# A change to a kernel

A Trainium2 kernel in Tile for eight cores. Each change is traced through the code before it is run; then its result is given, and at the end why.

## The inputs

From the reference program:

~~~python
D_MODEL = 1024
BATCH = 1
SEQ = 1024
DEPTH = 1
CHUNK = 64
N_MIXERS = 4
EPS = 1e-6
D_FF = 2816
NEG_INF = -1e30
HGRN_HEADS = 8
HGRN_HEAD_DIM = D_MODEL // HGRN_HEADS
GLA_HEADS = 4
GLA_KEY_DIM = D_MODEL // 2
GLA_VALUE_DIM = D_MODEL
GLA_HEAD_K = GLA_KEY_DIM // GLA_HEADS
GLA_HEAD_V = GLA_VALUE_DIM // GLA_HEADS
GLA_GATE_RANK = 16
GLA_GATE_NORMALIZER = 16.0
ATTN_HEADS = 16
ATTN_HEAD_DIM = D_MODEL // ATTN_HEADS
LEFT_CHUNKS = 8
BAND = (LEFT_CHUNKS + 1) * CHUNK
REL_CLIP = 2 * CHUNK
N_REL = REL_CLIP + CHUNK
LRU_WIDTH = D_MODEL
LRU_HEADS = 4
LRU_BLOCK = LRU_WIDTH // LRU_HEADS
CONV_WIDTH = 4
LRU_C = 8.0
kernel_name = 'hybrid_chunk_causal_encoder'
_drawn_inputs = setup_float32
def setup_float32(seed: int = 0) -> dict:
    key = jax.random.key(0)
    keys = iter(jax.random.split(key, 32))
    def normal(shape, scale):
        return scale * jax.random.normal(next(keys), shape, jnp.float32)
    n_a, n_b, n_c, n_d = [len(range(m, DEPTH, N_MIXERS)) for m in range(N_MIXERS)]
    d = D_MODEL
    a0 = jax.random.uniform(next(keys), (n_d, LRU_WIDTH), jnp.float32, minval=0.9, maxval=0.999)
    return {
        'x': normal((BATCH, SEQ, d), 1.0),
        'ffn_w_gate_up': normal((DEPTH, 2, d, 2 * D_FF), d ** -0.5),
        'ffn_w_down': normal((DEPTH, 2, D_FF, d), D_FF ** -0.5),
        'norm_gains': 1.0 + normal((DEPTH, 3, d), 0.02),
        'final_norm_gain': 1.0 + normal((d,), 0.02),
        'hgrn_w_in': normal((n_a, d, 4 * d), d ** -0.5),
        'hgrn_lower_bound_logits': normal((DEPTH + 1, d), 0.5),
        'hgrn_norm_gain': 1.0 + normal((n_a, HGRN_HEAD_DIM), 0.02),
        'hgrn_w_out': normal((n_a, d, d), d ** -0.5),
        'gla_w_in': normal((n_b, d, 2 * GLA_KEY_DIM + 2 * GLA_VALUE_DIM), d ** -0.5),
        'gla_w_gate_down': normal((n_b, d, GLA_GATE_RANK), d ** -0.5),
        'gla_w_gate_up': normal((n_b, GLA_GATE_RANK, GLA_KEY_DIM), GLA_GATE_RANK ** -0.5),
        'gla_gate_bias': normal((n_b, GLA_KEY_DIM), 0.1),
        'gla_norm_gain': 1.0 + normal((n_b, GLA_HEAD_V), 0.02),
        'gla_w_out': normal((n_b, GLA_VALUE_DIM, d), GLA_VALUE_DIM ** -0.5),
        'attn_w_qkv': normal((n_c, d, 3 * d), d ** -0.5),
        'attn_rel_bias': normal((n_c, ATTN_HEADS, N_REL), 0.1),
        'attn_w_out': normal((n_c, d, d), d ** -0.5),
        'lru_w_in': normal((n_d, d, 2 * LRU_WIDTH), d ** -0.5),
        'lru_conv_w': normal((n_d, CONV_WIDTH, LRU_WIDTH), CONV_WIDTH ** -0.5),
        'lru_conv_b': normal((n_d, LRU_WIDTH), 0.02),
        'lru_w_a': normal((n_d, LRU_HEADS, LRU_BLOCK, LRU_BLOCK), LRU_BLOCK ** -0.5),
        'lru_b_a': normal((n_d, LRU_WIDTH), 0.02),
        'lru_w_x': normal((n_d, LRU_HEADS, LRU_BLOCK, LRU_BLOCK), LRU_BLOCK ** -0.5),
        'lru_b_x': normal((n_d, LRU_WIDTH), 0.02),
        'lru_lambda': jnp.log(a0) - jnp.log1p(-a0),
        'lru_w_out': normal((n_d, LRU_WIDTH, d), LRU_WIDTH ** -0.5),
    }
def setup_float32(seed=0):
    import zlib
    import numpy as np
    out = dict(_drawn_inputs(seed))
    spreads = {}
    factors = {'norm_gains': 3.004, 'final_norm_gain': 2.703, 'hgrn_norm_gain': 5.301}
    for name, (base, spread) in spreads.items():
        noise = np.random.default_rng([zlib.crc32(name.encode()), seed]).standard_normal(out[name].shape)
        drawn = base * np.exp(spread * noise) if base else spread * noise
        out[name] = __import__('jax').numpy.asarray(drawn.astype(out[name].dtype))
    for name, factor in factors.items():
        out[name] = (out[name] * factor).astype(out[name].dtype)
    return out
def setup_inputs():
    return {k: jnp.asarray(v).astype(jnp.bfloat16) for k, v in setup_float32(0).items()}
~~~

## The kernel

This version passes the check below.

~~~python
import numpy as np
import concourse.bass as bass
from concourse import mybir
from concourse.kernels.custom_comms.operand import DstId, remote_transfer
from concourse.libnrt import CoreAddress, get_dma_mask_from_physical, logical_to_physical_core_id
BF = mybir.dt.bfloat16
F32 = mybir.dt.float32
I32 = mybir.dt.int32
U8 = mybir.dt.uint8
ALU = mybir.AluOpType
ACT = mybir.ActivationFunctionType
D = 1024
DFF = 2816
TS = [256, 256, 256, 256]
BASE = [sum(TS[:i]) for i in range(len(TS))]
TM = max(TS)
NB = len(TS)
OFF = [b // 8 for b in BASE]
EPS = 1e-6
QH = DFF // 4
MAGIC = 0x5F3759DF
RS = -0.3125
MXB = 1024 // TM
TB = TM // 8
PK = 128 // TB
NCM = TM // 128
def input_shard_spec():
    return {"ffn_w_down": (None, None, ("core_b", "hbm"), None)}
def _tables():
    s = np.arange(32)[:, None]
    t = np.arange(32)[None, :]
    masks = [(s == t)]
    for lev in range(5):
        h = 1 << lev
        masks.append(((s // h) % 2 == 0) & (t // h == s // h + 1))
    p = np.arange(128)
    comb = (p[:, None] % TB == p[None, :] % TB).astype(np.float32)
    tab = np.concatenate([np.eye(128), np.tile(masks[0], (4, 1)), comb], axis=1).astype(np.float32)
    return tab, np.concatenate([np.tile(x, (4, 4)) for x in masks[1:]], axis=1).astype(np.uint8)
class Flow:
    def __init__(self):
        self.t, self.tasks, self.ev = 0.0, [], {}
    def add(self, prio, gen):
        self.tasks.append([prio, len(self.tasks), 0.0, None, gen])
    def set(self, name, delay=0.0):
        self.ev[name] = self.t + delay
    def run(self):
        while self.tasks:
            best, soon = None, None
            for k in self.tasks:
                at = k[2]
                if k[3] is not None:
                    if k[3] not in self.ev:
                        continue
                    at = max(at, self.ev[k[3]])
                if at <= self.t + 1e-9:
                    if best is None or (k[0], k[1]) < (best[0], best[1]):
                        best = k
                elif soon is None or at < soon:
                    soon = at
            if best is None:
                assert soon is not None, [k[3] for k in self.tasks]
                self.t = soon
                continue
            try:
                w = next(best[4])
                if isinstance(w, tuple):
                    best[0] = w[0]
                elif isinstance(w, str):
                    best[3] = w
                else:
                    best[3], best[2] = None, self.t + (w or 0.0)
            except StopIteration:
                self.tasks.remove(best)
def kernel(tc, ins, outs):
    nc = tc.nc
    G = [list(range(8))]
    x = ins["x"][0]
    wgu = ins["ffn_w_gate_up"][0]
    wdn = ins["ffn_w_down"][0]
    gains = ins["norm_gains"][0]
    w_in = ins["hgrn_w_in"][0]
    w_out = ins["hgrn_w_out"][0]
    lbl = ins["hgrn_lower_bound_logits"]
    hng = ins["hgrn_norm_gain"]
    fng = ins["final_norm_gain"]
    out = outs[0][0]
    tab, lev = [nc.inline_tensor(t, name=n) for t, n in zip(_tables(), ("tab", "lev"))]
    pid = nc.partition_id([mybir.EngineType.SP])
    qi = pid % 4
    gi = pid // 4
    sp = nc.sync
    fl = Flow()
    last_mm = [None]
    def mm(o, lhsT, rhs, start, stop, **kw):
        last_mm[0] = nc.tensor.matmul(o, lhsT=lhsT, rhs=rhs, start=start, stop=stop, **kw)
        fl.t += max(int(np.prod(rhs.shape[1:])), 48) / 1950.0
    def tr(o, i, idn):
        nc.tensor.transpose(o, i, idn)
        fl.t += 0.066
    with (
        tc.sbuf_pool(name="const", bufs=1) as cp,
        tc.sbuf_pool(name="w", bufs=1) as wp,
        tc.sbuf_pool(name="act8", bufs=2) as a8,
        tc.sbuf_pool(name="mid", bufs=2) as md,
        tc.sbuf_pool(name="mx", bufs=MXB) as mx,
        tc.psum_pool(name="pmm", bufs=3) as pmm,
        tc.psum_pool(name="pmix", bufs=2) as pmix,
        tc.psum_pool(name="ptp", bufs=3) as ptp,
    ):
        def rsqrt(r, t, shape, add=None):
            p, n = shape
            y = md.tile([128, n], F32, name=f"ny{n}")[0:p, :]
            a = md.tile([128, n], F32, name=f"na{n}")[0:p, :]
            if add is not None:
                u = md.tile([128, n], F32, name=f"nt{n}")[0:p, :]
                nc.vector.tensor_scalar(u, t, add, None, ALU.add)
                t = u
            nc.vector.tensor_scalar(a.bitcast(I32), t.bitcast(I32), 1, None, ALU.arith_shift_right)
            nc.vector.tensor_scalar(y.bitcast(I32), a.bitcast(I32), -1.0, float(MAGIC), ALU.mult, ALU.add)
            if n == 1:
                nc.vector.scalar_tensor_tensor(a, y, t, y, ALU.mult, ALU.mult)
            else:
                nc.vector.tensor_tensor(a, y, y, ALU.mult)
                nc.vector.tensor_tensor(a, a, t, ALU.mult)
            w = md.tile([128, n], F32, name=f"nw{n}")[0:p, :]
            nc.vector.scalar_tensor_tensor(w, a, -4.2, a, ALU.add, ALU.mult)
            nc.vector.scalar_tensor_tensor(w, w, 7.0, a, ALU.add, ALU.mult)
            nc.vector.scalar_tensor_tensor(r, w, -7.0, y, ALU.add, ALU.mult)
        xs = [wp.tile([128, 2048], BF, name=f"xs{i}", tag=f"xs{i}") for i in range(2)]
        xtile = {}
        n = 0
        for b in range(NB):
            v = x[BASE[b]:BASE[b] + TS[b], :].rearrange("(t g) d -> t g d", g=2)
            for i in range(TS[b] // 256):
                xtile[b, i] = (xs[n // 2][:, n % 2 * D:n % 2 * D + D], v[i * 128:(i + 1) * 128, bass.ds(gi, 1), :])
                n += 1
        def load_x(b, i, q):
            dst, src = xtile[b, i]
            return q.dma_start(out=dst, in_=src[:, 0, :])
        wf = {}
        for f in range(2):
            wa = wp.tile([128, 8, 768], BF, name=f"wa{f}")
            wb = wp.tile([128, 8, 640], BF, name=f"wb{f}")
            wd = wp.tile([128, 6, D], BF, name=f"wd{f}")
            wf[f] = (wa, wb, wd)
        def ffn_loads(f):
            wa, wb, wd = wf[f]
            def cols(dst, lo, n, hf):
                return dst, wgu[f].rearrange("(k p) n -> p k n", p=128)[:, :, bass.ds(qi * QH + (hf * DFF + lo), n)]
            gu = [cols(wa[:, :, 0:320], 0, 320, 0), cols(wb[:, :, 0:256], 0, 256, 1),
                  cols(wb[:, :, 256:640], 320, 384, 0), cols(wa[:, :, 320:768], 256, 448, 1)]
            dn = [(wd[:, c:c + n, :], wdn[f][lo:lo + n * 128, :].rearrange("(c p) n -> p c n", p=128))
                  for c, n, lo in ((0, 2, 0), (2, 2, 320), (4, 1, 576))]
            dn += [(wd[64 * h:64 * h + 64, 5, 0:512], wdn[f][256:320, h * 512:h * 512 + 512]) for h in range(2)]
            return gu, dn
        def wcol(f, c, hf):
            wa, wb, _ = wf[f]
            if c == 5:
                return wa[:, :, 256:384]
            t, o = ((wa, 0), (wb, 0))[hf] if c < 2 else ((wb, 0), (wa, 128))[hf]
            return t[:, :, o + c * 128:o + c * 128 + 128]
        xk = list(xtile)
        load_x(*xk[0], sp)
        gp = nc.gpsimd
        tabf = cp.tile([128, 288], F32, name="tabf")
        mdiag, comb = tabf[:, 128:160], tabf[:, 160:288]
        mlev = cp.tile([128, 5, 4, 32], U8, name="mlev")
        nc.scalar.dma_start(out=tabf[:, 0:128], in_=tab[:, 0:128])
        gu0, dn0 = ffn_loads(0)
        nc.scalar.dma_start(out=dn0[2][0], in_=dn0[2][1])
        rows = cp.tile([32, 128], BF, name="rows")
        nc.vector.memset(rows[:], 0.0)
        nc.scalar.dma_start(out=rows[24:25, :], in_=hng[:, :])
        nc.scalar.dma_start(out=rows[0:24, :], in_=gains.rearrange("a (k p) -> (a k) p", p=128))
        rows2 = cp.tile([2, 128], BF, name="rows2")
        gf = cp.tile([128, D // PK], BF, name="gf")
        for q in range(PK):
            gp.dma_start(gf[q * TB:(q + 1) * TB, :], fng[q * (D // PK):(q + 1) * (D // PK)].unsqueeze(0).to_broadcast([TB, D // PK]))
        gff = cp.tile([128, D // PK], F32, name="gff")
        for dst, src in gu0[0:4]:
            sp.dma_start(out=dst, in_=src)
        load_x(*xk[1], sp)
        for dst, src in dn0[:2] + dn0[3:]:
            sp.dma_start(out=dst, in_=src)
        sp.dma_start(out=rows2[:], in_=lbl[:, bass.ds(pid * 128, 128)])
        xown = cp.tile([128, D], BF, name="xown")
        for b in range(NB):
            n = TS[b] // 8
            sp.dma_start(out=xown[OFF[b]:OFF[b] + n, :], in_=x[bass.ds(pid * n + BASE[b], n), :])
        chain = [load_x(*k, sp) for k in xk[2:4]]
        sp.dma_start(out=tabf[:, 128:288], in_=tab[:, 128:288])
        sp.dma_start(out=mlev[:].rearrange("p l c t -> p (l c t)"), in_=lev[:, :])
        win_t = wp.tile([128, 4096], BF, name="win", tag="win")
        win = win_t[:].rearrange("p (k n) -> p k n", k=8)
        wo, wo_t = [], []
        for hf in range(2):
            t = wp.tile([128, 4096], BF, name=f"wo{hf}", tag=f"wo{hf}")
            wo_t.append(t)
            wo.append(t[:].rearrange("p (h n) -> p h n", h=8))
        SYNC = mybir.DependencyInfo(mybir.DependencyClass.Sync, mybir.DependencyReason.DATA)
        def late_loads():
            yield 0
            gu1, dn1 = ffn_loads(1)
            jobs = [(win[:, :, j * 128:(j + 1) * 128],
                     w_in.rearrange("(k p) n -> p k n", p=128)[:, :, bass.ds(pid * 128 + j * D, 128)], 4) for j in (1, 0, 2, 3)]
            jobs += [(wo[hf], w_out.rearrange("(h p) n -> p h n", p=128)[:, :, hf * 512:(hf + 1) * 512], 2) for hf in range(2)]
            jobs += [(dst, src, 4 if dst.shape[2] < 300 else 2) for dst, src in gu1]
            jobs += [(dst, src, 1) for dst, src in dn1[:3]]
            jobs = [(dst[:, k:k + n, :], src[:, k:k + n, :]) for dst, src, n in jobs for k in range(0, dst.shape[1], n)] + dn1[3:]
            for dst, src in jobs:
                i = sp.dma_start(out=dst, in_=src)
                tc.add_manual_dep(i.ins, chain[-2].ins.name, SYNC)
                chain.append(i)
        ident = cp.tile([128, 128], BF, name="ident")
        nc.vector.tensor_copy(ident[:], tabf[:, 0:128])
        half = cp.tile([128, 128], BF, name="half")
        nc.vector.tensor_scalar(half[:], tabf[:, 0:128], 0.5, None, ALU.mult)
        ones = cp.tile([128, 128], BF, name="ones")
        nc.vector.memset(ones[:], 1.0)
        epsr = cp.tile([128, TB], BF, name="epsr")
        ehi = float((np.array([D * EPS / 64], np.float32).view(np.uint32) & np.uint32(0xFFFF0000)).view(np.float32)[0])
        nc.vector.memset(epsr[0:64, :], ehi)
        nc.vector.memset(epsr[64:128, :], D * EPS / 64 - ehi)
        warm = cp.tile([128, 1], F32, name="warm")
        epsd = cp.tile([128, 1], F32, name="epsd")
        nc.vector.memset(epsd[:], RS * RS * D * EPS)
        nc.scalar.activation(warm[:], ones[:, 0:1], ACT.Silu)
        gt = cp.tile([128, 32], F32, name="gt")
        lbt = cp.tile([128, 8], F32, name="lbt")
        fa, fb, na, nb1 = (lbt[:, i:i + 1] for i in (2, 3, 4, 5))
        amat = []
        for b in range(MXB):
            a = cp.tile([128, NCM, 128], BF, name=f"amat{b}")
            gp.memset(a[:], 0.0)
            amat.append(a)
        gp.tensor_scalar(gff[:], gf[:], float(np.sqrt(D) * RS), None, ALU.mult)
        xTo = cp.tile([128, 8, 128], BF, name="xTo")
        def warmup():
            p = pmm.tile([128, 512], F32, name="pw", tag="mm")
            for i in range(72):
                if i == 50:
                    consts0()
                nc.tensor.matmul(p[:, 0:128], lhsT=ones[:], rhs=ones[:], start=True, stop=True)
            yield 0
        def consts0():
            rp = ptp.tile([128, 32], BF, name="rp", tag="tp")
            tr(rp[:], rows[:], ident[0:32, 0:32])
            nc.vector.tensor_scalar(gt[:, 0:24], rp[:, 0:24], float(np.sqrt(D) * RS), None, ALU.mult)
            nc.vector.tensor_scalar(gt[:, 28:29], rp[:, 24:25], float(np.sqrt(128.0) * RS), None, ALU.mult)
        def consts():
            yield "gu00"
            yield 4.2
            rp = ptp.tile([128, 2], BF, name="rp2", tag="tp")
            tr(rp[:], rows2[:], ident[0:2, 0:2])
            nc.vector.tensor_copy(gt[:, 24:26], rp[:])
            nc.vector.tensor_tensor(lbt[:, 0:1], gt[:, 24:25], gt[:, 25:26], ALU.subtract)
            nc.scalar.activation(lbt[:, 1:2], lbt[:, 0:1], ACT.Tanh, scale=0.5)
            nc.vector.tensor_scalar(lbt[:, 2:3], lbt[:, 1:2], -0.25, 0.25, ALU.mult, ALU.add)
            nc.vector.tensor_scalar(lbt[:, 3:4], lbt[:, 1:2], 0.25, 0.75, ALU.mult, ALU.add)
            nc.vector.tensor_scalar(lbt[:, 4:5], lbt[:, 1:2], 0.25, -0.25, ALU.mult, ALU.add)
            nc.vector.tensor_scalar(lbt[:, 5:6], lbt[:, 1:2], -0.25, 0.25, ALU.mult, ALU.add)
            tp = ptp.tile([128, 8, 128], BF, name="tpo", tag="tp")
            for k in range(8):
                tr(tp[:, k, :], xown[:, k * 128:(k + 1) * 128], ident[:])
            nc.scalar.copy(xTo[:, 0:4, :], tp[:, 0:4, :])
            nc.vector.tensor_copy(xTo[:, 4:8, :], tp[:, 4:8, :])
        hT_of, recv_of = {}, {}
        def xprep(b):
            th = TS[b] // 2
            if b:
                yield f"gu0{b - 1}" if b == 1 else f"mid0{b - 1}"
            hp = a8.tile([128, 4 * TM], BF, name="hT", tag="hT")
            hT = hp[:, 0:8 * th].rearrange("p (k t) -> p k t", k=8)
            hT_of[0, b] = lambda k: hT[:, k, :]
            for i in range(th // 128):
                t = xtile[b, i][0]
                st = md.tile([128, 2], F32, name="st", bufs=4)
                sq = md.tile([128, D], BF, name="sq", bufs=1)
                i_sq = nc.scalar.activation(sq[:], t, ACT.Square, accum_out=st[:, 0:1])
                if b > 1:
                    tc.add_manual_dep(i_sq.ins, last_mm[0].ins.name, SYNC)
                rsqrt(st[:, 1:2], st[:, 0:1], (128, 1), D * EPS)
                xn = md.tile([128, D], BF, name="xn")
                nc.vector.tensor_scalar(xn[:], t, st[:, 1:2], None, ALU.mult)
                yield (4.0, 1.6, 4.2, 4.2)[b]
                dst = hT[:, :, i * 128:(i + 1) * 128]
                tps = []
                for u in range(2):
                    tp = ptp.tile([128, 4, 128], BF, name="tpx", tag="tp")
                    tps.append(tp)
                    for k in range(4):
                        tr(tp[:, k, :], xn[:, (4 * u + k) * 128:(4 * u + k + 1) * 128], ident[:])
                nc.vector.tensor_tensor(dst[:, 0:4, :], tps[0][:], gt[:, 0:4].unsqueeze(2).to_broadcast([128, 4, 128]), ALU.mult)
                for k in range(4):
                    nc.scalar.activation(dst[:, 4 + k, :], tps[1][:, k, :], ACT.Copy, scale=gt[:, 4 + k:5 + k])
            fl.set(f"hT{b}", 0.5)
        hids = []
        for i in range(2):
            h = cp.tile([128, 6, TM // 2], BF, name=f"hid{i}")
            nc.vector.memset(h[0:64, 5, :], 0.0)
            hids.append(h)
        nhid = [0]
        def ffn(f, b, j=None):
            th = TS[b] // 2
            yield f"hT{b}" if f == 0 else f"h2{b}"
            hT = hT_of[f, b]
            bj, end = b, b == NB - 1 and j != 0
            if j is not None:
                th, bj, whole = th // 2, f"{b}{'ab'[j]}", hT
                hT = lambda k: whole(k)[:, :, j * (th // 8):(j + 1) * (th // 8)]
            wd = wf[f][2]
            hid = hids[nhid[0] % 2]
            nhid[0] += 1
            late = f == 0 and b == 0
            c = 0
            while c < 6:
                n = 3 if late and c == 2 else 1
                if n > 1:
                    pg, pu = [pmm.tile([128, 4, 128], F32, name="pgu", tag="mm") for _ in range(2)]
                else:
                    p = pmm.tile([128, 2, 256], F32, name="pgu", tag="mm")
                    pg, pu = p[:, 0:1, :], p[:, 1:2, :]
                for hf in range(2 if c < 5 else 1):
                    for i in range(n):
                        for k in range(8):
                            mm((pu if hf else pg)[:, i, 0:th], wcol(f, c + i, hf)[:, k], hT(k), k == 0, k == 7)
                        if c + i < 5 and (hf, i) != (1, n - 1):
                            yield 0
                sg = md.tile([128, 3, 128], BF, name="sg")
                if c < 5:
                    nc.scalar.activation(sg[:, 0:n, 0:th], pg[:, 0:n, 0:th], ACT.Silu)
                    nc.vector.tensor_tensor(hid[:, c:c + n, 0:th], sg[:, 0:n, 0:th], pu[:, 0:n, 0:th], ALU.mult)
                else:
                    nc.scalar.activation(sg[64:128, 0, 0:th], pg[0:64, 0, 0:th], ACT.Silu)
                    nc.vector.tensor_tensor(hid[64:128, c, 0:th], sg[64:128, 0, 0:th], pg[64:128, 0, 0:th], ALU.mult)
                    nc.vector.tensor_copy(hid[0:64, c, 0:th], hid[64:128, c, 0:th])
                c += n
                if c == 3:
                    fl.set(f"mid{f}{b}")
                if c == 6 and f == 1 and end:
                    nc.scalar.activation(warm[64:128, :], sg[64:128, 0, 0:1], ACT.Sqrt, scale=0.0, bias=epsd[64:128, :])
                yield 0
            fl.set(f"gu{f}{bj}")
            part_t = a8.tile([128, 4 * TM], BF, name="part", tag="part")
            part = part_t[:, 0:8 * th].rearrange("p (s d t) -> p s d t", s=8, d=8)
            pds = {}
            if not late:
                yield (3.1,)
                yield 0.3
            steps = [(0, (0, 1)), (0, (2, 3)), (0, (4,)), (None, (5,)), (1, (0, 1)), (1, (2, 3)), (1, (4,))]
            if late:
                steps = [(0, (0, 1)), (1, (0, 1)), (0, (2, 3)), (1, (2, 3)), (0, (4,)), (1, (4,)), (None, (5,))]
            left = {0: 6, 1: 6}
            for n, (d2, cs) in enumerate(steps):
                for c in cs:
                    for d1 in range(4):
                        for h in (0, 1) if c == 5 else (d2,):
                            if h not in pds:
                                pds[h] = pmm.tile([128, 4, th], F32, name="pd", tag="mm")
                            first, last = left[h] == 6 and d1 == 0, left[h] == 1 and d1 == 3
                            if c < 5:
                                mm(pds[h][:, d1, :], wd[:, c, h * 512 + d1 * 128:h * 512 + d1 * 128 + 128], hid[:, c, 0:th], first, last)
                            else:
                                nc.tensor.matmul(pds[h][:, d1, :], lhsT=wd[64 * h:64 * h + 64, c, d1 * 128:d1 * 128 + 128],
                                                 rhs=hid[64 * h:64 * h + 64, c, 0:th], start=first, stop=last, tile_position=(64 * h, 0))
                                fl.t += th / 3900.0
                            if d1 == 3:
                                left[h] -= 1
                for h in list(pds):
                    if left[h] == 0:
                        dst = part[:, :, h * 4:h * 4 + 4, :].rearrange("p s d t -> p d s t")
                        nc.scalar.copy(dst, pds.pop(h)[:].rearrange("p d (s t) -> p d s t", s=8))
                        left[h] = -1
                if n < len(steps) - 1:
                    yield 0
            recv = a8.tile([128, 4 * TM], BF, name="recv", tag="recv")
            rv = recv[:, 0:8 * th].rearrange("p (r n) -> p r n", r=8)
            with tc.collective(replica_groups=G, shared_outs=[rv], sems=1, stream=f"part{f}{j}") as cc:
                inc = cc.remote_dma_broadcast_einops(rv, part.rearrange("p s d t -> p s (d t)"), remote_sem=cc.sems[0],
                                                     rearrange="R p S n -> S p R n")
                cc.wait_inc(cc.sems[0], inc, acquire=[rv])
            recv_of[f, bj] = rv
            fl.set(f"sent{f}{bj}", 0.2)
            fl.set(f"recv{f}{bj}", 3.2)
        def reduce_parts(f, b, tb, first):
            rv = recv_of[f, b].rearrange("p (g r) (d t) -> p g r d t", g=2, d=8)
            acc_t = ptp.tile([128, 512], F32, name="acc", tag="tp")
            acc = acc_t[:, 0:8 * tb].rearrange("p (d t g) -> p d g t", d=8, g=2)
            for r in range(4):
                mm(acc, (half if f == 0 else ident)[:], rv[:, :, r, :, :].rearrange("p g d t -> p d g t"), r == 0, first is None and r == 3)
            if first is not None:
                mm(acc, ident[:], first.rearrange("p d (t g) -> p d g t", g=2), False, True)
            return acc_t[:, 0:8 * tb].rearrange("p (d t) -> p d t", d=8)
        x2T = cp.tile([128, 8, 128], F32, name="x2T")
        hag_of, ro_of = {}, {}
        def normT(src, tb, gidx, dst, split=False, keep=None):
            sq = md.tile([128, 512], BF, name="sqT")
            sqv = sq[:, 0:8 * tb].rearrange("p (k t) -> p k t", k=8)
            xg = md.tile([128, 512], F32, name="xg", bufs=1)
            xgv = xg[:, 0:8 * tb].rearrange("p (k t) -> p k t", k=8)
            with tc.high_priority():
                nc.scalar.activation(sqv, src, ACT.Square)
                if keep is not None:
                    nc.scalar.copy(keep, src)
                    src = keep
                nc.vector.tensor_tensor(xgv, src, gt[:, gidx * 8:gidx * 8 + 8].unsqueeze(2).to_broadcast([128, 8, tb]), ALU.mult)
            yield 1.0
            ss = ptp.tile([128, tb], F32, name="ss", tag="tp")
            with tc.high_priority():
                for k in range(8):
                    mm(ss[:], ones[:], sqv[:, k, :], k == 0, False)
                mm(ss[:], ones[:], epsr[:, 0:tb], False, True)
                r = md.tile([128, tb], F32, name=f"nr{tb}")
                rsqrt(r[:], ss[:], (128, tb))
                if split:
                    for g in range(2):
                        nc.vector.tensor_tensor(dst[:, 4 * g, :, :], xgv.rearrange("p d (t g) -> p d t g", g=2)[:, :, :, g],
                                                r[:].rearrange("p (t g) -> p t g", g=2)[:, :, g].unsqueeze(1).to_broadcast([128, 8, tb // 2]),
                                                ALU.mult)
                        cp3 = nc.scalar.copy if g else nc.vector.tensor_copy
                        cp3(dst[:, 4 * g + 1:4 * g + 4, :, :].rearrange("p s d t -> p s (d t)"),
                            dst[:, 4 * g, :, :].rearrange("p d t -> p (d t)").unsqueeze(1).to_broadcast([128, 3, 4 * tb]))
                else:
                    nc.vector.tensor_tensor(dst, xgv, r[:].unsqueeze(1).to_broadcast([128, 8, tb]), ALU.mult)
        def reduce1(b):
            yield f"recv0{b}"
            tb = TS[b] // 8
            c0 = OFF[b]
            a = reduce_parts(0, b, tb, xTo[:, :, c0:c0 + tb])
            ho = md.tile([128, 512], BF, name="ho")
            hv = ho[:, 0:8 * tb].rearrange("p (d t) -> p d t", d=8)
            for w in normT(a, tb, 1, hv, keep=x2T[:, :, c0:c0 + tb]):
                yield w
            hag = a8.tile([128, 8 * TM], BF, name="hag", tag="hag", bufs=2)
            hgv = hag[:, 0:64 * tb].rearrange("p (d r t) -> p d r t", d=8, r=8)
            with tc.collective(replica_groups=G, shared_outs=[hgv], sems=1, stream="h") as cc:
                inc = cc.remote_dma_broadcast_einops(hgv, hv, remote_sem=cc.sems[0], repeat="R p d t -> S p d R t")
                cc.wait_inc(cc.sems[0], inc, acquire=[hgv])
            hag_of[b] = hag[:, 0:64 * tb].rearrange("p (d t) -> p d t", d=8)
            fl.set(f"hag{b}", 5.2)
        pj = {}
        def proj(b):
            yield f"hag{b}"
            T = TS[b]
            NC = T // 128
            hag = hag_of[b]
            ps = {}
            for nm, j in (("f", 1), ("q", 0)):
                p = pmm.tile([128, 512], F32, name=f"p{nm}", tag="mm")
                for k in range(8):
                    mm(p[:, 0:T], win[:, k, j * 128:(j + 1) * 128], hag[:, k, :], k == 0, k == 7)
                    if k == 3:
                        yield 0
                ps[nm] = p[:, 0:T]
                if nm == "f":
                    th = mx.tile([128, TM], F32, name="th")[:, 0:T]
                    nc.scalar.activation(th, ps["f"], ACT.Tanh, scale=0.5)
                    kG = mx.tile([128, TM], BF, name="kG")[:, 0:T]
                    nc.scalar.activation(kG, th, ACT.Identity, scale=na, bias=nb1)
                    nc.vector.tensor_scalar(th, th, fa, fb, ALU.mult, ALU.add)
                    fg = th
                yield 0
            qs = mx.tile([128, TM], BF, name="qs")[:, 0:T]
            nc.scalar.activation(qs, ps["q"], ACT.Silu)
            qF = mx.tile([128, TM], BF, name="qF")[:, 0:T]
            nc.vector.tensor_tensor(qF, qs, fg, ALU.mult)
            v = mx.tile([128, NCM, 128], BF, name="v")
            gg = mx.tile([128, NCM, 128], BF, name="gg")
            pj[b] = [fg, kG, qs, qF, v, gg]
            fl.set(f"kq{b}", 1.2)
            for c2 in range(NC // 2):
                p = pmm.tile([128, 2, 256], F32, name="pvg", tag="mm")
                for c1 in range(2):
                    c = c2 * 2 + c1
                    for k in range(8):
                        mm(p[:, c1, :], hag[:, k, c * 128:(c + 1) * 128], win[:, k, 256:512], k == 0, k == 7)
                    yield 0
                nc.scalar.copy(v[:, 2 * c2:2 * c2 + 2, :], p[:, :, 0:128])
                nc.scalar.activation(gg[:, 2 * c2:2 * c2 + 2, :], p[:, :, 128:256], ACT.Silu)
            fl.set(f"vg{b}", 1.0)
        state = {"S": None}
        def mixer(b):
            T = TS[b]
            NC = T // 128
            yield f"kq{b}"
            fg, kG, qs, qF, v, gg = pj[b]
            am_t = mx.tile([128, NCM, 32], BF, name="am")
            am = am_t[:, 0:NC, :]
            A = amat[b % MXB]
            def blocks32(dst, kt, qt):
                for c in range(NC):
                    for j in range(4):
                        o = c * 128 + j * 32
                        nc.tensor.matmul(dst[32 * j:32 * j + 32, c, :], lhsT=kt[:, o:o + 32], rhs=qt[:, o:o + 32], start=True, stop=True,
                                         tile_position=(0, 32 * j))
                        fl.t += 0.025
            p = pmix.tile([128, 4, 32], F32, name="psc", tag="mix")
            blocks32(p, kG, qs)
            nc.vector.tensor_tensor(am, p[:, 0:NC, :], mdiag.unsqueeze(1).to_broadcast([128, NC, 32]), ALU.mult)
            P = fg
            dl = 1.1 if T == 512 else 0.8
            for lev in range(7):
                h = 1 << lev
                nb = T // (2 * h)
                if lev < 5:
                    p = pmix.tile([128, 4, 32], F32, name="psc", tag="mix")
                    blocks32(p, kG, qF)
                elif lev == 5:
                    p = pmix.tile([128, 4, 32], F32, name="ps5", tag="mix")
                    for c in range(NC):
                        for m in range(2):
                            o = c * 128 + 64 * m
                            nc.tensor.matmul(p[64 * m:64 * m + 32, c, :], lhsT=kG[:, o:o + 32], rhs=qF[:, o + 32:o + 64], start=True,
                                             stop=True, tile_position=(0, 64 * m))
                            fl.t += 0.025
                else:
                    p = pmix.tile([128, 4, 64], F32, name="ps6", tag="mix")
                    for c in range(NC):
                        o = c * 128
                        nc.tensor.matmul(p[0:64, c, :], lhsT=kG[:, o:o + 64], rhs=qF[:, o + 64:o + 128], start=True, stop=True,
                                         tile_position=(0, 0))
                        fl.t += 0.033
                P2 = P.rearrange("p (n two) -> p n two", two=2)
                q4 = qF.rearrange("p (n two h) -> p n two h", two=2, h=h)
                k4 = kG.rearrange("p (n two h) -> p n two h", two=2, h=h)
                nc.vector.tensor_tensor(q4[:, :, 1, :], q4[:, :, 1, :], P2[:, :, 0:1].to_broadcast([128, nb, h]), ALU.mult)
                nc.vector.tensor_tensor(k4[:, :, 0, :], k4[:, :, 0, :], P2[:, :, 1:2].to_broadcast([128, nb, h]), ALU.mult)
                Pn = mx.tile([128, TM // (2 * h)], F32, name=f"P{lev}")[:, 0:nb]
                nc.vector.tensor_tensor(Pn, P2[:, :, 0], P2[:, :, 1], ALU.mult)
                P = Pn
                if lev < 5:
                    nc.vector.copy_predicated(am, mlev[:, lev, 0:NC, :], p[:, 0:NC, :])
                    if lev == 4:
                        for j in range(4):
                            nc.scalar.copy(A[32 * j:32 * j + 32, 0:NC, 32 * j:32 * j + 32], am[32 * j:32 * j + 32, :, :])
                elif lev == 5:
                    for m in range(2):
                        nc.scalar.copy(A[64 * m:64 * m + 32, 0:NC, 64 * m + 32:64 * m + 64], p[64 * m:64 * m + 32, 0:NC, :])
                else:
                    nc.scalar.copy(A[0:64, 0:NC, 64:128], p[0:64, 0:NC, :])
                yield dl
            yield f"vg{b}"
            tk = ptp.tile([128, 4, 128], BF, name="tk", tag="tp")
            for c in range(NC):
                tr(tk[:, c, :], kG[:, c * 128:(c + 1) * 128], ident[:])
            kT = mx.tile([128, NCM, 128], BF, name="kT", bufs=2)
            nc.scalar.copy(kT[:, 0:NC, :], tk[:, 0:NC, :])
            po = pmm.tile([128, 4, 128], F32, name="po", tag="mm")
            So = state["S"]
            U = pmix.tile([128, 4, 128], F32, name="U", tag="mix")
            yield 1.0
            for c in range(NC):
                mm(U[:, c, :], kT[:, c, :], v[:, c, :], True, True)
            for c in range(NC):
                So = state["S"]
                mm(po[:, c, :], A[:, c, :], v[:, c, :], True, So is None)
                if So is not None:
                    Sb = mx.tile([128, 128], BF, name="Sb", bufs=4)
                    nc.vector.tensor_copy(Sb[:], So[:])
                    mm(po[:, c, :], qF[:, c * 128:(c + 1) * 128], Sb[:], False, True)
                if not (b == NB - 1 and c == NC - 1):
                    Sn = mx.tile([128, 128], F32, name="Sn", bufs=4)
                    if So is None:
                        nc.vector.tensor_copy(Sn[:], U[:, c, :])
                    else:
                        nc.vector.scalar_tensor_tensor(Sn[:], So[:], P[:, c:c + 1], U[:, c, :], ALU.mult, ALU.add)
                    state["S"] = Sn
                yield 1.2
            fl.set(f"state{b}")
            ov = mx.tile([128, NCM, 128], F32, name="ov", bufs=2)
            nc.scalar.copy(ov[:, 0:NC, :], po[:, 0:NC, :])
            osq = mx.tile([128, 128], BF, name="osq", bufs=2)
            oss = mx.tile([128, 8], F32, name="oss")
            for c in range(NC):
                nc.scalar.activation(osq[:], ov[:, c, :], ACT.Square, accum_out=oss[:, c:c + 1])
            rsqrt(oss[:, 4:4 + NC], oss[:, 0:NC], (128, NC), 128.0 * 128.0 * EPS)
            og = mx.tile([128, NCM, 128], BF, name="og", bufs=2)
            for c in range(NC):
                nc.vector.scalar_tensor_tensor(og[:, c, :], ov[:, c, :], oss[:, 4 + c:5 + c], gg[:, c, :], ALU.mult, ALU.mult)
            yield 4.4
            to = ptp.tile([128, 512], BF, name="to", tag="tp")
            for c in range(NC):
                tr(to[:, c * 128:(c + 1) * 128], og[:, c, :], ident[:])
            oT = mx.tile([128, TM], BF, name="oT", bufs=2)
            nc.scalar.activation(oT[:, 0:T], to[:, 0:T], ACT.Copy, scale=gt[:, 28:29])
            ro = mx.tile([128, TM], BF, name="ro")[:, 0:T].rearrange("p (r t) -> p r t", r=8)
            with tc.collective(replica_groups=G, shared_outs=[ro], sems=1, stream="o") as cc:
                inc = cc.remote_dma_broadcast_einops(ro, oT[:, 0:T].rearrange("p (s t) -> p s t", s=8), remote_sem=cc.sems[0],
                                                     rearrange="R p S n -> S p R n")
                cc.wait_inc(cc.sems[0], inc, acquire=[ro])
            ro_of[b] = ro
            fl.set(f"ro{b}", 2.8)
        def outproj(b):
            yield f"ro{b}"
            tb = TS[b] // 8
            og = ptp.tile([128, 256], F32, name="og", tag="tp")
            for r in range(8):
                for j in range(4):
                    nc.tensor.matmul(og[j * TB:j * TB + TB, :], lhsT=ro_of[b][:, r, :], rhs=wo[j // 2][:, r, j % 2 * 256:j % 2 * 256 + 256],
                                     start=r == 0, stop=r == 7, tile_position=(0, j * TB))
                    fl.t += 0.033
            oc = md.tile([128, 256], BF, name="oc")
            nc.scalar.copy(oc[:], og[:])
            yield 0.8
            ot = ptp.tile([128, 2, 128], BF, name="ot", tag="tp")
            for i in range(2):
                tr(ot[:, i, :], oc[:, i * 128:i * 128 + 128], ident[:])
            acc = ot[:].rearrange("p i (j t) -> p j i t", j=4)
            x2 = x2T[:, :, OFF[b]:OFF[b] + tb]
            x4 = x2.rearrange("p (j i) t -> p j i t", i=2)
            nc.vector.tensor_tensor(x4, acc, x4, ALU.add)
            yield 0.8
            hd = md.tile([128, 8, 8, TB // 2], BF, name="hd", bufs=1)[:, :, :, 0:tb // 2]
            for w in normT(x2, tb, 2, hd, split=True):
                yield w
            h2 = a8.tile([128, 4 * TM], BF, name="h2", tag="h2")
            hv = h2[:, 0:32 * tb].rearrange("p (r n) -> p r n", r=8)
            with tc.collective(replica_groups=G, shared_outs=[hv], sems=1, stream="h2") as cc:
                inc = cc.remote_dma_broadcast_einops(hv, hd.rearrange("p s d t -> p s (d t)"), remote_sem=cc.sems[0],
                                                     rearrange="R p S n -> S p R n")
                cc.wait_inc(cc.sems[0], inc, acquire=[hv])
            hw = hv.rearrange("p r (d t) -> p r d t", d=8)
            hT_of[1, b] = lambda k: hw[:, :, k, :]
            fl.set(f"h2{b}", 5.2)
        def to_rank0(cc, dsts, src, tb):
            for arm in tc.SwitchCoreId([mybir.EngineType.Pool], n=128):
                r = arm.logical % 8
                base = arm.logical - r
                phys = [logical_to_physical_core_id(base + i, arm.pa.node_id) for i in range(8)]
                peer = CoreAddress.from_physical(phys[0])
                masks = [get_dma_mask_from_physical(p, phys[0]) for p in phys]
                eng = [1 << i for i in range(16) if masks[r] >> i & 1]
                n = len(eng) // 4
                cc.remote_dma_fused([
                    remote_transfer(dst_ids=[DstId(peer.rid, peer.pnc)], dma_engine_mask=sum(eng[q * n:q * n + n]), remote_sem=cc.sems[0].sem,
                                    src=src[q * TB:q * TB + tb, :], dst=dsts[q // 2][:, r, q % 2 * 256:q % 2 * 256 + 256])
                    for q in range(4)])
                if r == 0:
                    cc.wait_inc(cc.sems[0], sum(bin(m).count("1") for m in masks), acquire=dsts)
        z2 = [cp.tile([128, 8, TB], BF, name=f"z2{j}") for j in range(2)]
        for t in z2:
            nc.gpsimd.memset(t[:], 0.0)
        flat = [t[:].rearrange("p k n -> p (k n)") for t in wf[0]] + [win_t[:], wo_t[0][:], wo_t[1][:]]
        def final(b, j=None):
            bj = b if j is None else f"{b}{'ab'[j]}"
            tb, o = (TB, 0) if j is None else (TB // 2, j * (TB // 2))
            late, last = b >= NB - 2, j == 1
            yield f"recv1{bj}"
            a = reduce_parts(1, bj, tb, None)
            z = md.tile([128, 8, TB], BF, name="z", bufs=1) if j is None else z2[j]
            nc.vector.scalar_tensor_tensor(z[:, :, 0:tb], a, -0.5 if last else 0.5, x2T[:, :, OFF[b] + o:OFF[b] + o + tb], ALU.mult,
                                           ALU.subtract if last else ALU.add)
            yield 0.8
            tp = ptp.tile([128, 256], BF, name="tpz", tag="tp")
            for k in range(8):
                m = k // 2 * TB
                nc.tensor.transpose(tp[m:m + TB, (k % 2) * 128:(k % 2) * 128 + 128], z[:, k, :], ident[:], tile_position=(0, m))
                fl.t += 0.066
            fs = md.tile([128, 2], F32, name="fs")
            zs = md.tile([128, 512], BF, name="sqT")
            nc.scalar.activation(zs[:, 0:256], tp[:], ACT.Square, accum_out=fs[:, 0:1])
            if last:
                zg = md.tile([128, 256], F32, name="zg", bufs=1)
                nc.vector.tensor_tensor(zg[:], tp[:], gff[:], ALU.mult)
            yield 1.2
            ss = ptp.tile([128, 1], F32, name="ssz", tag="tp")
            mm(ss[:], comb, fs[:, 0:1], True, True)
            if j == 0:
                yield f"sent1{b}b"
            y = md.tile([128, 256], BF, name="y")
            if last:
                sd = md.tile([128, 1], F32, name="sd")
                nc.scalar.activation(sd[:], ss[:], ACT.Sqrt, scale=RS * RS, bias=epsd[:])
                nc.vector.reciprocal(fs[:, 1:2], sd[:])
                nc.vector.tensor_scalar(y[:], zg[:], fs[:, 1:2], None, ALU.mult)
            else:
                rsqrt(fs[:, 1:2], ss[:], (128, 1), D * EPS)
                nc.vector.scalar_tensor_tensor(y[:], tp[:], fs[:, 1:2], gff[:], ALU.mult, ALU.mult)
            rows_out = out[BASE[b]:BASE[b] + TS[b], :].rearrange("(r t) d -> t r d", t=TB)
            if late:
                i = 2 * (b - NB + 2 + (j or 0))
                ys = [t[0:tb, 0:4096].rearrange("p (r n) -> p r n", r=8) for t in flat[i:i + 2]]
                with tc.collective(replica_groups=G, shared_outs=ys, sems=1, stream=f"y{bj}") as cc:
                    to_rank0(cc, ys, y, tb)
                with tc.If(pid == 0):
                    for h in range(2):
                        sp.dma_start(out=rows_out[o:o + tb, :, h * 512:h * 512 + 512], in_=ys[h])
            else:
                yall = a8.tile([128, 8, TB * 8], BF, name="yall", tag="yall", bufs=2)
                with tc.collective(replica_groups=G, shared_outs=[yall[:]], sems=1, stream="y") as cc:
                    inc = cc.remote_dma_broadcast_einops(yall[:], y[:], remote_sem=cc.sems[0], repeat="R p n -> S p R n")
                    cc.wait_inc(cc.sems[0], inc, acquire=[yall[:]])
                for q in range(4):
                    sp.dma_start(out=rows_out[:, :, q * 256:q * 256 + 256], in_=yall[q * TB:q * TB + TB, :, :])
        with tc.manual_schedule(engines={mybir.EngineType.PE}):
            for b in range(NB):
                fl.add(0 if b == 0 else 1, xprep(b))
                fl.add(4, ffn(0, b))
                fl.add(2, reduce1(b))
                fl.add(3.5, proj(b))
                fl.add(3, mixer(b))
                fl.add(3.2, outproj(b))
                for j in (None,) if b < NB - 1 else (0, 1):
                    fl.add(5, ffn(1, b, j))
                    fl.add(3.3, final(b, j))
            fl.add(1, consts())
            fl.add(-1, warmup())
            fl.add(0, late_loads())
            fl.run()
~~~

## The check

Each version is built for the chip and then run in the instruction-level simulator with its race detector on. The run must end, and the outputs must be finite and agree with the reference within bounds. A version can fail by a data race, a semaphore race, a deadlock, NaN or inf, wrong values, a read of memory that it has not written, or a refusal by the build. The simulator fills memory that was never written with NaN and refuses most reads of bytes that still belong to an earlier tile. Tile gives a tile its slot at its first write; tiles of one tag take their slots in the order in which the code first writes them, while other ready work may be reordered; a deadlock over slots is found when the kernel is built.

## Change 1, to the kernel above

~~~diff
--- before.py
+++ after.py
@@ -95,6 +95,11 @@
     def mm(o, lhsT, rhs, start, stop, **kw):
         last_mm[0] = nc.tensor.matmul(o, lhsT=lhsT, rhs=rhs, start=start, stop=stop, **kw)
         fl.t += max(int(np.prod(rhs.shape[1:])), 48) / 1950.0
+    held = [0]
+    def bank(n=1):
+        while held[0] > 3 - n:
+            yield 0.1
+        held[0] += n
     def tr(o, i, idn):
         nc.tensor.transpose(o, i, idn)
         fl.t += 0.066
@@ -316,6 +321,7 @@
             c = 0
             while c < 6:
                 n = 3 if late and c == 2 else 1
+                yield from bank(2 if n > 1 else 1)
                 if n > 1:
                     pg, pu = [pmm.tile([128, 4, 128], F32, name="pgu", tag="mm") for _ in range(2)]
                 else:
@@ -335,6 +341,7 @@
                     nc.scalar.activation(sg[64:128, 0, 0:th], pg[0:64, 0, 0:th], ACT.Silu)
                     nc.vector.tensor_tensor(hid[64:128, c, 0:th], sg[64:128, 0, 0:th], pg[64:128, 0, 0:th], ALU.mult)
                     nc.vector.tensor_copy(hid[0:64, c, 0:th], hid[64:128, c, 0:th])
+                held[0] -= 2 if n > 1 else 1
                 c += n
                 if c == 3:
                     fl.set(f"mid{f}{b}")
@@ -353,11 +360,13 @@
                 steps = [(0, (0, 1)), (1, (0, 1)), (0, (2, 3)), (1, (2, 3)), (0, (4,)), (1, (4,)), (None, (5,))]
             left = {0: 6, 1: 6}
             for n, (d2, cs) in enumerate(steps):
+                for h in (0, 1) if d2 is None else (d2,):
+                    if h not in pds:
+                        yield from bank()
+                        pds[h] = pmm.tile([128, 4, th], F32, name="pd", tag="mm")
                 for c in cs:
                     for d1 in range(4):
                         for h in (0, 1) if c == 5 else (d2,):
-                            if h not in pds:
-                                pds[h] = pmm.tile([128, 4, th], F32, name="pd", tag="mm")
                             first, last = left[h] == 6 and d1 == 0, left[h] == 1 and d1 == 3
                             if c < 5:
                                 mm(pds[h][:, d1, :], wd[:, c, h * 512 + d1 * 128:h * 512 + d1 * 128 + 128], hid[:, c, 0:th], first, last)
@@ -372,6 +381,7 @@
                         dst = part[:, :, h * 4:h * 4 + 4, :].rearrange("p s d t -> p d s t")
                         nc.scalar.copy(dst, pds.pop(h)[:].rearrange("p d (s t) -> p d s t", s=8))
                         left[h] = -1
+                        held[0] -= 1
                 if n < len(steps) - 1:
                     yield 0
             recv = a8.tile([128, 4 * TM], BF, name="recv", tag="recv")
@@ -447,6 +457,7 @@
             hag = hag_of[b]
             ps = {}
             for nm, j in (("f", 1), ("q", 0)):
+                yield from bank()
                 p = pmm.tile([128, 512], F32, name=f"p{nm}", tag="mm")
                 for k in range(8):
                     mm(p[:, 0:T], win[:, k, j * 128:(j + 1) * 128], hag[:, k, :], k == 0, k == 7)
@@ -460,16 +471,20 @@
                     nc.scalar.activation(kG, th, ACT.Identity, scale=na, bias=nb1)
                     nc.vector.tensor_scalar(th, th, fa, fb, ALU.mult, ALU.add)
                     fg = th
-                yield 0
+                    held[0] -= 1
+                    yield 0
             qs = mx.tile([128, TM], BF, name="qs")[:, 0:T]
             nc.scalar.activation(qs, ps["q"], ACT.Silu)
+            held[0] -= 1
             qF = mx.tile([128, TM], BF, name="qF")[:, 0:T]
             nc.vector.tensor_tensor(qF, qs, fg, ALU.mult)
             v = mx.tile([128, NCM, 128], BF, name="v")
             gg = mx.tile([128, NCM, 128], BF, name="gg")
             pj[b] = [fg, kG, qs, qF, v, gg]
             fl.set(f"kq{b}", 1.2)
+            yield 0
             for c2 in range(NC // 2):
+                yield from bank()
                 p = pmm.tile([128, 2, 256], F32, name="pvg", tag="mm")
                 for c1 in range(2):
                     c = c2 * 2 + c1
@@ -478,6 +493,7 @@
                     yield 0
                 nc.scalar.copy(v[:, 2 * c2:2 * c2 + 2, :], p[:, :, 0:128])
                 nc.scalar.activation(gg[:, 2 * c2:2 * c2 + 2, :], p[:, :, 128:256], ACT.Silu)
+                held[0] -= 1
             fl.set(f"vg{b}", 1.0)
         state = {"S": None}
         def mixer(b):
@@ -499,7 +515,7 @@
             blocks32(p, kG, qs)
             nc.vector.tensor_tensor(am, p[:, 0:NC, :], mdiag.unsqueeze(1).to_broadcast([128, NC, 32]), ALU.mult)
             P = fg
-            dl = 1.1 if T == 512 else 0.8
+            dl = 1.15
             for lev in range(7):
                 h = 1 << lev
                 nb = T // (2 * h)
@@ -546,12 +562,13 @@
                 tr(tk[:, c, :], kG[:, c * 128:(c + 1) * 128], ident[:])
             kT = mx.tile([128, NCM, 128], BF, name="kT", bufs=2)
             nc.scalar.copy(kT[:, 0:NC, :], tk[:, 0:NC, :])
-            po = pmm.tile([128, 4, 128], F32, name="po", tag="mm")
             So = state["S"]
             U = pmix.tile([128, 4, 128], F32, name="U", tag="mix")
             yield 1.0
             for c in range(NC):
                 mm(U[:, c, :], kT[:, c, :], v[:, c, :], True, True)
+            yield from bank()
+            po = pmm.tile([128, 4, 128], F32, name="po", tag="mm")
             for c in range(NC):
                 So = state["S"]
                 mm(po[:, c, :], A[:, c, :], v[:, c, :], True, So is None)
@@ -570,6 +587,7 @@
             fl.set(f"state{b}")
             ov = mx.tile([128, NCM, 128], F32, name="ov", bufs=2)
             nc.scalar.copy(ov[:, 0:NC, :], po[:, 0:NC, :])
+            held[0] -= 1
             osq = mx.tile([128, 128], BF, name="osq", bufs=2)
             oss = mx.tile([128, 8], F32, name="oss")
             for c in range(NC):
~~~

### Trace

1. Hunks in the diff's order.
   - `held = [0]` and the generator `bank(n)`: a trace-time count for the three slots of pool `pmm`, tag "mm".
   - `ffn`, gate/up: `yield from bank(2 if n > 1 else 1)` before the "pgu" tiles, and `held[0] -= 2 if n > 1 else 1` after their readers.
   - `ffn`, down: the "pd" tiles are created at the head of a step after `bank()`, with `held[0] -= 1` after the copy into `part`.
   - `proj`: `bank()` before "pf", "pq" and "pvg", with matching decrements. The `yield 0` after q moves to after `fl.set(f"kq{b}", 1.2)`.
   - `mixer`: `dl` becomes 1.15. "po" is created after the U matmuls and after `bank()`. A decrement follows `nc.scalar.copy(ov...)`.

2. Does `bank` work under `Flow.run`? It yields the float 0.1, which is neither tuple nor string, so the run sets `best[3], best[2] = None, self.t + 0.1`. If nothing else is ready, `self.t = soon` advances the clock. `held` is a list, so all closures share it. All four callers are already generators, so `yield from` is legal in each. A task that gets its slots returns without yielding, so test and increment cannot be split by another task.

3. Does the count balance? For ffn(0,0), `late` is true. Trips c=0 and c=1 take 1 and return 1. At c=2, n=3: it waits until held is at most 1, takes 2, and returns 2 while `n` is still 3, since `c += n` comes after. At c=5, n=1: it takes 1 and returns 1 past the else branch. Other ffn trips are six times +1/-1. `proj` takes and returns one each for f and q, and one for the single c2 trip (NC = 2). `mixer` takes one and returns one. Each decrement is traced after the last reader of its tile: the Silu and product, the Tanh, the qs Silu, the two pvg activations, the `part` copy, the `ov` copy. No leak is found.

4. Are the pd tiles still created once? Non-late steps start `(0,(0,1))`: h=0 enters `pds`, held +1. Steps 1 and 2 find it present, and left[0] falls 6 to 1. Step 3 is `(None,(5,))`: `(0, 1)` finds h=1 missing and takes a bank. At c=5, h=0 has left 1, so d1=3 is its stop; h=1 has left 6, so d1=0 is its start. Then left[0]=0 and pds.pop(0) is followed by held -1. Steps 4 to 6 use only h=1, still present, with left[1] going 5 to 0, then a pop and -1. Late order: h=0 at step 0, h=1 at step 1, both pop in the last step. No step names an h already popped. The first/last flags are the old ones, and each pd still has its own bank, so one group's start does not clear another pd's bits.

5. Can the waits cycle? The only task that asks for a bank while holding one is an ffn with pd0 asking for pd1. proj and po holders release without asking again; a gate/up holder does too. A cycle therefore needs three ffns that each hold a pd0 at once. An ffn in its down part has priority 3.1 and yields 0 between steps, while an ffn in gate/up has 4 or 5. So a second ffn can finish gate/up only during the first one's 0.3 pause or while the first polls. If the first polls, a freed slot comes with a yield at which the clock has already moved by whole matmuls, so the poller is ready and wins over priority 4. A third ffn would need to finish its last gate chunk in the same short window. Eight matmuls with th=128 take 8*0.0656 = 0.52, longer than the 0.3 pause, so two in down is conceivable and three is remote. This suspicion is not shut by a hard line, but by those priorities.

6. PE order against the slots. `tc.manual_schedule(engines={PE})` fixes the order of the matmuls, so a fourth live "mm" tile ahead of the last matmul of one of the three would block PE for ever. The count forbids exactly that: at any first write at most two other counted tiles have untraced accessors. The uncounted tile is the `warmup` one, and that task has priority -1 and writes all of it without a yield inside.

7. `proj` without the yield between q and `qs`. The q iteration leaves the loop after its eight matmuls, then `nc.scalar.activation(qs, ps["q"], ACT.Silu)` reads them. `fg` was set in the f iteration and is read by the qF product. `pj[b]` and `kq{b}` are set before the moved yield, so a mixer woken there finds all six entries. v and gg are filled later, and the mixer waits on `vg{b}` before it uses them. Closed.

8. `po` moved. Its first write is `mm(po[:, c, :], A[:, c, :], v[:, c, :], True, So is None)`, after creation. Each c finishes its group before the next start, so clearing the bank's bits at c=1 hurts nothing; the Trainium skill (PSUM) says the data itself stays. U matmuls now precede the bank wait, so a U may stay live in pmix while another mixer's psc tiles use the second slot. Each psc has its writers and readers traced in one piece. If a second U is live too, a third mixer's psc makes PE wait for a U's readers; those are DVE copies or `scalar_tensor_tensor` on `So`, `P` and U, which need no later matmul. That wait ends.

9. State order. `state["S"]` is read at trace time, and no task waits on `state{b}`. Can mixer(b+1) enter its c loop before mixer(b) has left its updates? Consecutive `kq` events are separated at least by most of a projection: f and q each cost 8*256/1950 = 1.05, and pvg 2.1, about 4.2 together. Both mixers spend 7*1.15 = 8.05 in the levels, and only 1.2 lies between a mixer's two state updates. A mixer stuck in `bank()` has priority 3, better than 3.1, 3.5, 4 and 5, and the lower index wins between two mixers. So it takes the first freed slot; a slip of about 3 units (4.2 less 1.2) would be needed for overtaking. Order 0,1,2,3 holds on these numbers.

10. `hids` alternates two buffers through `nhid`. Would a third ffn start writing a buffer whose down reads are untraced? ffn(1,0) needs `h20`. After ffn(0,0) come 3.2 for recv, 5.2 for hag, proj, 1.2, at least 8.05 of levels, 1.0, 2.4, 4.4, 2.8, the out projection and 5.2: well over 30. The other three ffn(0,b) cost about 8.7 each, some 26, plus interleaved work. The larger `dl` pushes ffn(1,0) later, away from the overlap. The ffn(1,b) then share priority 5 and run by index. Margins here improve rather than shrink.

11. Other pools. `ptp` holders in `final` and `outproj` are unaltered and run mostly after the mixers. The 3a wait on `sent13b` holds tp and ss, but ffn uses no ptp tile, so 3b reaches that event. mx has four buffers for four blocks, so "th", "kG" and "P{lev}" need no slot reuse. No shape, operand, collective or semaphore changes, and no tile size grows.

12. Weighing. No certain fault was found. The riskiest new access is the pd1 request made while pd0 is held; only three simultaneous down phases would cycle, and priority 3.1 over 4 and 5 keeps that away. Second is mixer state order, held by the 4.2 projection spacing against 1.2. The forecast is that the version passes.

Verdict before the run: it passes the check (chance of passing: 86 in 100).

### Result

The version passed the check.

## Why change 1 passed

A near version deadlocked:

~~~text
concourse.bass_interp.DeadlockException: Deadlock detected!
Tile pd_1276 (needed by I-1277, InstMatmult from kernel.py::365) is waiting for a slot of tag 'mm' of pool 'pmm' (bufs=3); all of that tag's slots are held by pd_1235, pgu_1226, po_1221.
If the tiles on a line above must be live at the same time, raise bufs= for their tag or give some of them another tag.
Core 0, ins I-1278, InstMatmult from kernel.py::365 deadlocked waiting for instruction I-1277, InstMatmult from kernel.py::365 to start in instruction I-1278
Core 0, ins I-1279, InstMatmult from kernel.py::365 deadlocked waiting for instruction I-1277, InstMatmult from kernel.py::365 to start in instruction I-1279
[cut]
~~~

From that version to this one (the hunks that bear on the fault; 5 others are left out):

~~~diff
--- before.py
+++ after.py
@@ -96,4 +96,9 @@
         last_mm[0] = nc.tensor.matmul(o, lhsT=lhsT, rhs=rhs, start=start, stop=stop, **kw)
         fl.t += max(int(np.prod(rhs.shape[1:])), 48) / 1950.0
+    held = [0]
+    def bank(n=1):
+        while held[0] > 3 - n:
+            yield 0.1
+        held[0] += n
     def tr(o, i, idn):
         nc.tensor.transpose(o, i, idn)
@@ -317,4 +322,5 @@
             while c < 6:
                 n = 3 if late and c == 2 else 1
+                yield from bank(2 if n > 1 else 1)
                 if n > 1:
                     pg, pu = [pmm.tile([128, 4, 128], F32, name="pgu", tag="mm") for _ in range(2)]
@@ -336,4 +342,5 @@
                     nc.vector.tensor_tensor(hid[64:128, c, 0:th], sg[64:128, 0, 0:th], pg[64:128, 0, 0:th], ALU.mult)
                     nc.vector.tensor_copy(hid[0:64, c, 0:th], hid[64:128, c, 0:th])
+                held[0] -= 2 if n > 1 else 1
                 c += n
                 if c == 3:
@@ -354,9 +361,11 @@
             left = {0: 6, 1: 6}
             for n, (d2, cs) in enumerate(steps):
+                for h in (0, 1) if d2 is None else (d2,):
+                    if h not in pds:
+                        yield from bank()
+                        pds[h] = pmm.tile([128, 4, th], F32, name="pd", tag="mm")
                 for c in cs:
                     for d1 in range(4):
                         for h in (0, 1) if c == 5 else (d2,):
-                            if h not in pds:
-                                pds[h] = pmm.tile([128, 4, th], F32, name="pd", tag="mm")
                             first, last = left[h] == 6 and d1 == 0, left[h] == 1 and d1 == 3
                             if c < 5:
@@ -373,4 +382,5 @@
                         nc.scalar.copy(dst, pds.pop(h)[:].rearrange("p d (s t) -> p d s t", s=8))
                         left[h] = -1
+                        held[0] -= 1
                 if n < len(steps) - 1:
                     yield 0
@@ -547,10 +563,11 @@
             kT = mx.tile([128, NCM, 128], BF, name="kT", bufs=2)
             nc.scalar.copy(kT[:, 0:NC, :], tk[:, 0:NC, :])
-            po = pmm.tile([128, 4, 128], F32, name="po", tag="mm")
             So = state["S"]
             U = pmix.tile([128, 4, 128], F32, name="U", tag="mix")
-            yield 1.3
+            yield 1.0
             for c in range(NC):
                 mm(U[:, c, :], kT[:, c, :], v[:, c, :], True, True)
+            yield from bank()
+            po = pmm.tile([128, 4, 128], F32, name="po", tag="mm")
             for c in range(NC):
                 So = state["S"]
@@ -571,4 +588,5 @@
             ov = mx.tile([128, NCM, 128], F32, name="ov", bufs=2)
             nc.scalar.copy(ov[:, 0:NC, :], po[:, 0:NC, :])
+            held[0] -= 1
             osq = mx.tile([128, 128], BF, name="osq", bufs=2)
             oss = mx.tile([128, 8], F32, name="oss")
~~~

The place most easily broken is the slots of tag `mm` in pool `pmm`, `bufs=3`. `tc.manual_schedule(engines={mybir.EngineType.PE})` fixes the order in which `Flow` emits matmuls. A tile needing a fourth slot is fatal if all three holders still need PE work behind it.

The near version's message shows this: `pd_1276` waits while `pd_1235`, `pgu_1226` and `po_1221` hold every slot. There the down phase created `pd` whenever `h not in pds`, with no regard for the mixer's `po`, kept across its `yield 1.2`, or a gate/up tile kept across `yield 0`. Likely `pd_1235` and `pd_1276` are the two halves of one ffn; the message does not say so.

In the passing version `while held[0] > 3 - n:` makes the task poll before it emits that matmul. The ffn then yields, so the `po` or `pgu` owner can emit its remaining matmuls and readers and reach its `held[0] -= ...`. Only then is the new `pd` created and written, so at most two holders still have PE work behind it, and the third slot is freed by work already emitted. `po` is now also created after the U matmuls, just before its own first write. The deciding rule, slots of one tag against a fixed order, comes from the code and the message. The build found the near version's deadlock, so nothing of it reached a chip.

The trace in hindsight. The forecast was right. Step 6 decided it: the count stops a fourth live `mm` tile from being placed ahead of its holders' last matmuls.

Step 5 is false at "a freed slot comes with a yield at which the clock has already moved by whole matmuls". The mixer frees `po` after its last `yield 1.2` and the `ov` copy, with no matmul in between; `pvg` is likewise freed just after a `yield 0`. A poller may have up to 0.1 left, so a ready task of lower priority could take the slot. For the same reason step 9's "So it takes the first freed slot" is not certain for a polling mixer.

Step 5's "An ffn in its down part has priority 3.1" is false for ffn(0,0): `if not late:` guards both `yield (3.1,)` and the 0.3 pause, so that task stays at priority 4 and leads the other first ffns only by its lower index.

Step 2's "All four callers" is a miscount: `yield from bank` stands on five lines in three generators, `ffn`, `proj` and `mixer`.

Step 6's "writes all of it" is false: `warmup` writes `p[:, 0:128]` of 512 columns. Its "of one of the three" is too wide as well: PE blocks for ever only when all three holders still need PE work behind the new tile.

The pass settles, for this schedule, step 5's three-ffn doubt and step 9's estimate of the state order.

To carry over. When generator tasks share a PSUM tag under a fixed PE order, check that at a new tile's first matmul not all holders of the tag's slots still need PE work behind it; one way is that each task reserves its slot before emitting the tile's first matmul and releases it only after emitting the last reader. Then check which tasks ask for a slot while holding one.
